# A change to a kernel

A Trainium2 kernel in Tile. Each change is traced through the code before it is run; then its result is given, and at the end why.

## The inputs

From the reference program:

~~~python
D_MODEL = 2048
BATCH = 1
SEQ = 512
DEPTH = 1
DEC_BATCH = 8
DEC_SEQ = 4
PAST_LEN = 2048
PAGE_SIZE = 128
RMS_EPS = 1e-6
MIX_WIDTH = D_MODEL
HGRN_EXPAND = 128
HGRN_VAL_WIDTH = MIX_WIDTH // 2
HGRN_HEADS = HGRN_VAL_WIDTH // HGRN_EXPAND
HGRN_DK = HGRN_EXPAND
HGRN_DV = HGRN_VAL_WIDTH // HGRN_HEADS
HGRN_KEY_WIDTH = HGRN_HEADS * HGRN_DK
HGRN_CHUNK = 16
SWA_WIDTH = MIX_WIDTH - HGRN_VAL_WIDTH
SWA_HEAD_DIM = 64
SWA_HEADS = SWA_WIDTH // SWA_HEAD_DIM
SWA_KV_HEADS = 2
SWA_GROUP = SWA_HEADS // SWA_KV_HEADS
SWA_KV_WIDTH = SWA_KV_HEADS * SWA_HEAD_DIM
SWA_WINDOW = 128
REL_BUCKETS = 32
REL_MAX_EXACT = REL_BUCKETS // 2
REL_MAX_DIST = 128
N_MEM = 256
MEM_HEADS = 4
MEM_HEAD_DIM = 128
MEM_WIDTH = MEM_HEADS * MEM_HEAD_DIM
FFN_HIDDEN = -(-8 * D_MODEL // (3 * 256)) * 256
IN_SIZES = (HGRN_KEY_WIDTH, HGRN_KEY_WIDTH, HGRN_VAL_WIDTH, HGRN_VAL_WIDTH,
            SWA_WIDTH, SWA_KV_WIDTH, SWA_KV_WIDTH)
IN_WIDTH = sum(IN_SIZES)
~~~

The reference program's inputs, by name, type and shape:

~~~text
x_prompt: float32 [1, 512, 2048]
x_sample: float32 [8, 4, 2048]
state_hgrn: float32 [1, 8, 8, 128, 128]
cache_swa_k: float32 [1, 8, 128, 2, 64]
cache_swa_v: float32 [1, 8, 128, 2, 64]
cache_mem_k: float32 [1, 8, 256, 4, 128]
cache_mem_v: float32 [1, 8, 256, 4, 128]
mem_prompt: float32 [1, 256, 2048]
norm_mix_w: float32 [1, 2048]
w_in: float32 [1, 2048, 5376]
hgrn_lb_logits: float32 [2, 1024]
hgrn_onorm_w: float32 [1, 128]
swa_sinks: float32 [1, 16]
rel_bias: float32 [32, 16]
w_out: float32 [1, 2048, 2048]
norm_xattn_w: float32 [1, 2048]
mem_norm_w: float32 [1, 2048]
w_mq: float32 [1, 2048, 512]
w_mk: float32 [1, 2048, 512]
w_mv: float32 [1, 2048, 512]
w_mo: float32 [1, 512, 2048]
norm_ffn_w: float32 [1, 2048]
w_gate: float32 [1, 2048, 5632]
w_up: float32 [1, 2048, 5632]
w_down: float32 [1, 5632, 2048]
norm_final_w: float32 [2048]
~~~

## The kernel

This version passes the check below. Parts that the changes do not touch are left out, as marked.

~~~python
import math
from collections import deque
from contextlib import ExitStack
from itertools import chain, count, cycle
import concourse.bass as bass
import concourse.tile as tile
from concourse import mybir
from concourse._compat import with_exitstack
F32 = mybir.dt.float32
F32R = mybir.dt.float32r
U8 = mybir.dt.uint8
AF = mybir.ActivationFunctionType
# ... lines 13 to 16 left out
P = 128
D = 2048
KD = D // P
TP = 512
DB, DS = 8, 4
TS = DB * DS
TT = TP + TS
# ... lines 24 to 27 left out
NM = 256
MH = 4
MW = MH * P
# ... lines 31 to 33 left out
WCH = 8
HALF = ((0, TT // 2), (TT // 2, TT))
XH = ((0, 256), (256, TT))
KORD = tuple(range(8, 16)) + tuple(range(8))
SPLIT = ALU.subtract
@with_exitstack
def hybrid_step(ctx: ExitStack, tc: tile.TileContext, a):
    nc = tc.nc
    dma = nc.sync.dma_start
    dma2 = nc.gpsimd.dma_start
    def pool(name, bufs=1, **kw):
        return ctx.enter_context(tc.tile_pool(name=name, bufs=bufs, **kw))
    cst = pool("cst")
    wst = pool("wst", bufs=2)
    big = pool("big")
    xn_ctx = ctx.enter_context(ExitStack())
    xnp = xn_ctx.enter_context(tc.tile_pool(name="xnp", bufs=1, side="right"))
    ps_acc = pool("ps_acc", bufs=2, space=PSUM)
    ps_s = pool("ps_s", space=PSUM)
    dpool = pool("dpool", space=DRAM)
    def ps(name, tag="t"):
        return ps_s.tile([P, 512], F32, tag=tag, name=name, bufs=2 if tag == "s" else 1)
    def acc_tile(name):
        return ps_acc.tile([P, 2, 512], F32, tag="acc", name=name)
# ... lines 58 to 65 left out
    def rsqrt(out, v, t, preload=True):
# ... lines 67 to 72 left out
        nc.vector.scalar_tensor_tensor(out, t, 1.5, out, ALU.add, ALU.mult)
    VEC, VT = {}, {}
    def load_vecs(rows_in, name, parts, eng):
        n = sum(x.shape[0] for _, x in parts)
        row = rows_in.tile([n, P], F32, name=name + "_row")
        r0 = 0
        for nm, src in parts:
            eng(row[r0 : r0 + src.shape[0], :], src)
            VEC[nm] = (name, r0)
            r0 += src.shape[0]
# ... lines 83 to 88 left out
    def vcol(nm, k):
        t, c = VEC[nm]
        return VT[t][:, c + k : c + k + 1]
# ... lines 92 to 94 left out
    def load_part(w, k0, n, n0, width=P):
        m = n * width
        raw = wst.tile([P, WCH * P], F32, tag="raw", name="wraw", bufs=3)
        src = w[k0 * P : (k0 + n) * P, n0 : n0 + width]
        dma(
            raw[:, :m].rearrange("p (k n) -> p k n", n=width),
            src.rearrange("(k p) n -> p k n", p=P),
        )
        hi = wst.tile([P, WCH * P], F32R, tag="hi", name="whi")
        lo = wst.tile([P, WCH * P], F32R, tag="lo", name="wlo")
        cs = [slice(j * width, (j + 1) * width) for j in range(n)]
        for s in cs if width == MW else (slice(0, m),):
            nc.scalar.copy(hi[:, s], raw[:, s])
            nc.vector.tensor_tensor(lo[:, s], raw[:, s], hi[:, s].bitcast(F32), SPLIT)
        return [(hi[:, s], lo[:, s]) for s in cs]
    def stream(w, kr0, chunks, n0, width=P):
        for c0, n in chunks:
            for j, part in enumerate(load_part(w, kr0 + c0, n, n0, width)):
                yield c0 + j, *part
    CK = ((8, 8), (0, 8))
    def gemm(acc, w, kr0, chunks, n0, xs, cols, parts=None):
        n = sum(c for _, c in chunks)
        for j, (k, hi, lo) in enumerate(parts or stream(w, kr0, chunks, n0)):
            xh, xl = xs[k][:2]
            for wt, xt, first, last in (
                (hi, xh, j == 0, False),
                (hi, xl, False, False),
                (lo, xh, False, j == n - 1),
            ):
                for i, (b, e) in enumerate(cols):
                    nc.tensor.matmul(
                        acc[:, i, : e - b], wt, xt[:, b:e], start=first, stop=last
                    )
    def halves(t):
        return t.rearrange("p (a c) -> p a c", a=2)
    def xgroups():
        out = []
        for g in range(4):
            xh = xnp.tile([P, 4, TT], F32R, tag=f"xh{g}", name=f"xh{g}")
            xl = xnp.tile([P, 4, TT], F32R, tag=f"xl{g}", name=f"xl{g}")
            out += [(xh[:, j], xl[:, j], xh, xl) for j in range(4)]
        return out
    R = big.tile([P, TT], F32, tag="R", name="R1")
# ... lines 138 to 140 left out
    xT_d = dpool.tile([P, KD, TT], F32, name="xT_d")
# ... lines 142 to 146 left out
    with tc.tile_pool(name="ini", bufs=1) as ini:
        load_vecs(ini, "vec0", [("mix", rows(a["norm_mix_w"]))], dma)
        relx = ini.tile([33, NH], F32, name="relx")
        nc.gpsimd.memset(relx[32:33], 1.0)
        dma2(relx[:32], a["rel_bias"])
        oh = ini.tile([33, 3 * P], F32, name="oh")
        dma2(oh, a["c_oh"])
# ... lines 154 to 157 left out
        dma(xsa, a["x_sample"].rearrange("b t d -> (b t) d"))
        for c in (2, 3, 0, 1):
            xas[c] = ini.tile([P, 4, DC], F32, name=f"xa{c}")
            dma(xas[c], xp[:, :, c * DC : (c + 1) * DC])
            if c == 2:
                first_w = stream(w_in, 0, CK, C_SK)
                first_part = next(first_w)
        pt = ps("xs_ps").rearrange("p (k t) -> p k t", k=KD)
        for k in range(KD):
            nc.tensor.transpose(pt[:, k], xsa[:, k * P : (k + 1) * P], ident[:TS, :TS])
        xss = ini.tile([P, KD, TS], F32, name="xss")
        nc.scalar.copy(xss, pt)
        dma2(xT_d[:, :, TP:], xss)
        xsw = ini.tile([P, KD, TS], F32, name="xsw")
        nc.vector.tensor_tensor(
            xsw, pt, vcols("mix", 0, KD)[:, :, None].to_broadcast([P, KD, TS]), ALU.mult
        )
        for g in (2, 3, 0, 1):
            _, _, xh, xl = xn1[4 * g]
            src = xsw[:, 4 * g : 4 * g + 4]
            nc.scalar.copy(xh[:, :, TP:], src)
            nc.vector.tensor_tensor(
                xl[:, :, TP:], src, xh[:, :, TP:].bitcast(F32), SPLIT
            )
        for n, k in enumerate(KORD):
            pt = ps("xt_ps", ("s", "s", "o")[n % 3])
            xa = xas[k // 4]
            for t in range(4):
                xt_ins = nc.tensor.transpose(
                    pt[:, t * P : (t + 1) * P], xa[:, t, (k % 4) * P : (k % 4 + 1) * P], ident
                )
            xh, xl = (x[:, :TP] for x in xn1[k][:2])
            xh_ins = nc.scalar.activation(xh, pt, AF.Copy, scale=vcol("mix", k))
            xl_ins = nc.vector.scalar_tensor_tensor(
                xl, pt, vcol("mix", k), xh.bitcast(F32), ALU.mult, SPLIT
            )
            xsp = ini.tile([P, TP], F32, tag="xsp", name="xsp", bufs=9)
            if n % 3 == 2:
                nc.vector.tensor_copy(xsp, pt)
            else:
                nc.scalar.copy(xsp, pt)
            spill = dma2(xT_d[:, k, :TP], xsp)
        def first_norm():
# ... lines 201 to 213 left out
            nc.vector.tensor_reduce(v1, ssp, AX.X, ALU.add)
            nc.vector.tensor_scalar(v1, v1, 1.0 / D, EPS, ALU.mult, ALU.add)
# ... lines 216 to 229 left out
            nc.vector.tensor_copy(R[:, :TP], pt)
            nc.vector.tensor_copy(R[:, TP:], pt2[:, :TS])
# ... lines 232 to 234 left out
        es_ = ini.tile([NH, 3 * P], F32, name="e_sb")
        nc.scalar.copy(es_, pe[:NH, : 3 * P])
        e_d = dpool.tile([NH, 3 * P], F32, name="e_d")
        dma2(e_d, es_)
        with tc.issue_after(xh_ins.ins), tc.issue_after(xl_ins.ins):
            first_norm()
        with tc.issue_after(spill.ins):
            mf = ini.tile([P, 8, P // 2], F32, name="mf")
            dma2(mf, a["c_masks"])
            nc.gpsimd.tensor_copy(masks, mf)
            load_vecs(
                ini,
                "vec1",
                [
                    ("xat", rows(a["norm_xattn_w"])),
                    ("mem", rows(a["mem_norm_w"])),
                    ("ffn", rows(a["norm_ffn_w"])),
                    ("fin", a["norm_final_w"].rearrange("(k p) -> k p", p=P)),
                    ("lb", rows(a["hgrn_lb_logits"])),
                    ("on", a["hgrn_onorm_w"]),
                ],
                dma2,
            )
    M = [big.tile([P, 4, TT], F32, tag=f"res{g}", name=f"mix{g}") for g in range(4)]
    def mixt(k):
        return M[k // 4][:, k % 4, :]
    def in_tile(n0, parts=None):
        acc = acc_tile("in_ps")
        gemm(acc, w_in, 0, CK, n0, xn1, HALF, parts)
        return acc[:, :, : TT // 2]
# ... lines 265 to 273 stand in the diff
            before = now
        yield from before
    wparts = parts_ahead()
    def add_in(name, n0, done):
        wants.extend((w_in, n0, k0, n, P) for k0, n in CK)
        def run():
            acc = acc_tile("in_ps")
            for j in range(KD):
                k, hi, lo = next(wparts)
                xh, xl = xn1[k][:2]
                for wt, xt, at in ((hi, xh, 0), (hi, xl, 1), (lo, xh, 2)):
                    for i, (b, e) in enumerate(HALF):
                        nc.tensor.matmul(
                            acc[:, i, : e - b], wt, xt[:, b:e],
                            start=j + at == 0, stop=j == KD - 1 and at == 2,
                        )
                    yield
            done(acc[:, :, : TT // 2])
            made.add(name)
        line.append(run())
    def draw(n):
        while n > 0 and line:
            try:
                next(line[0])
                n -= 1
            except StopIteration:
                line.popleft()
    def need(name):
        while name not in made:
            draw(1)
    HD = 64
    NB = TP // P
    def softmax(s, w, keys, n, pool_, tag):
        nm = pool_.tile([P, n], F32, tag=tag + "nm", name=tag + "nm", bufs=3)
        den = pool_.tile([P, n], F32, tag=tag + "den", name=tag + "den", bufs=3)
        nc.vector.tensor_reduce(nm, s[:, :, w], AX.X, ALU.max, negate=True)
# ... lines 310 to 319 left out
    hg_ctx = ExitStack()
    hg = hg_ctx.enter_context(tc.tile_pool(name="hg", bufs=1))
    hgs = hg_ctx.enter_context(tc.tile_pool(name="hgs", bufs=1))
    sc_ctx = ExitStack()
    sc = sc_ctx.enter_context(tc.tile_pool(name="swc", bufs=1))
    swp_ctx = ExitStack()
    sw = swp_ctx.enter_context(tc.tile_pool(name="swp", bufs=1))
    flip = sw.tile([P, P], F32, name="flip")
    dma2(flip, a["c_flip"])
    sinks = sw.tile([P, NH], F32, name="sinks")
    dma2(sinks, a["swa_sinks"].to_broadcast([P, NH]))
    kA = hg.tile([P, TT], F32, tag="q", name="kA")
    nc.vector.tensor_tensor(halves(kA), in_tile(C_SK, chain([first_part], first_w)), halves(R), ALU.mult)
    ksm = sc.tile([P, TS], F32, name="ksm")
    nc.scalar.copy(ksm, kA[:, TP:TT])
    vT = hg.tile([P, TT], F32, tag="vT", name="svT", bufs=2)
    nc.vector.tensor_tensor(halves(vT), in_tile(C_SV), halves(R), ALU.mult)
    krow, vrow = (hg.tile([P, NB, P], F32, tag=t, name=n) for t, n in (("kn", "krow"), ("vn", "vrow")))
    for dst, src in ((krow, kA), (vrow, vT)):
        pt = ps("v_ps")
        for b in range(NB):
            nc.tensor.transpose(pt[:, b * P : (b + 1) * P], src[:, b * P : (b + 1) * P], ident)
        nc.scalar.copy(dst, pt.rearrange("p (b d) -> p b d", b=NB))
    kz = sw.tile([P, KV, 2, TP], F32, name="kz")
# ... lines 344 to 352 left out
    dma2(kz[HD:, 0, 1], kz[:HD, 0, 0])
    dma2(kz[:HD, 1, 0], kz[HD:, 1, 1])
# ... lines 355 to 357 left out
    for kv in range(KV):
        c0 = HD * (1 + 2 * kv)
        nc.scalar.copy(vpad[:, :, c0 : c0 + HD], pv4[:, :, kv])
    for nm, x in (("p_swa_k", krow), ("p_swa_v", vrow)):
        dma2(a[nm][0, 0].rearrange("t v d -> t (v d)"), x[:, NB - 1])
    pn = ps("n_ps")
    nc.tensor.transpose(pn[:TS, P : 2 * P], kA[:, TP:TT], ident)
    nc.tensor.transpose(pn[:TS, 2 * P : 3 * P], vT[:, TP:TT], ident)
    knew = sc.tile([TS, P], F32, name="knew")
    nc.scalar.copy(knew, pn[:TS, P : 2 * P])
    vnew = sc.tile([P, 2, P], F32, name="vnew")
    nc.gpsimd.memset(vnew, 0.0)
    nc.scalar.copy(vnew[:TS, 0], pn[:TS, 2 * P : 3 * P])
# ... lines 371 to 373 left out
    def swa_tile(i):
        bias_of[i] = sw.tile([P, 2, 2 * P], F32, tag="bias", name="bias", bufs=2)
        src = e_d[:]
        dma2(
            bias_of[i],
            bass.AP(
                tensor=src.tensor, offset=src.offset + 2 * i * 3 * P,
# ... lines 381 to 383 left out
    def swa_q(i):
        def done(acc):
            nc.vector.scalar_tensor_tensor(
                halves(mixt(i)), acc, HD**-0.5, halves(R), ALU.mult, ALU.mult
            )
        add_in(("sq", i), C_SQ + i * P, done)
    def swa_scores(i, qb):
        kv, nk = i // 4, min(qb + 1, 2) * P
        k0 = (NB - 1 - qb) * P
        sp = ps("s_ps", "s")[:, : 2 * nk].rearrange("p (h k) -> p h k", h=2)
        nc.tensor.matmul(
            sp, mixt(i)[:, qb * P : (qb + 1) * P], kz[:, kv, :, k0 : k0 + nk],
# ... lines 396 to 401 left out
        nc.vector.tensor_tensor(s[:, :, keys], sp, bias_of[i][:, :, :nk], ALU.add)
        softmax(s, slice(0, nk + 1), keys, 2, sw, "w")
    def swa_turn(i, qb):
# ... lines 405 to 415 left out
        pT = sw.tile([P, 4, P], F32, tag="pT", name="pT", bufs=2)
        nc.scalar.copy(
# ... lines 418 to 420 left out
    def swa_values(i, qb):
        kv, nb = i // 4, min(qb + 1, 2)
        pT = p_of.pop((i, qb))
        if qb == 0:
            po_of[i] = ps("o_ps", "o")
        po = po_of[i]
        for j in range(2 * nb):
            kb, par = j // 2, j % 2
            v0 = HD * (1 + 2 * kv - par)
            nc.tensor.matmul(
                po[:, qb * P : (qb + 1) * P], vpad[:, qb - kb, v0 : v0 + P], pT[:, j],
                start=(j == 0), stop=(j == 2 * nb - 1),
            )
        if qb == NB - 1:
            nc.scalar.copy(mixt(8 + i)[:, :TP], po)
    eh = hg.tile([P, H, H], F32, name="eh")
    dma2(eh, a["c_eh"])
    m32 = hg.tile([TS, DB], F32, name="m32")
    dma2(m32, a["c_m32"])
    mq = hg.tile([P, DB, TS], F32, name="mq")
    dma2(mq, a["c_mq"])
# ... lines 442 to 453 left out
    nc.vector.tensor_scalar(hml, lb, -0.5, 0.5, ALU.mult, ALU.add)
    nc.vector.tensor_add(lb, lb, hml)
    onh = hg.tile([P, 1], F32, name="onh")
    nc.vector.tensor_scalar(onh, vcol("on", 0), 0.5, None, ALU.mult)
# ... lines 458 to 465 left out
    dma2(sel4, a["c_sel4"])
# ... lines 467 to 488 left out
        for nm, c0, done in (
            ("f", C_F, done_f), ("q", C_Q, done_q), ("v", C_I, done_v), ("g", C_G, done_g)
        ):
# ... lines 492 to 494 left out
    mem_ctx = ExitStack()
    keep = {}
    def others():
        yield from swa_sample()
        mkp = mem_ctx.enter_context(tc.tile_pool(name="mkp", bufs=1, side="right"))
        keep["kmT"] = mkp.tile([P, MH, NM], F32, name="kmT")
        keep["vm"] = mkp.tile([P, NMT, MW], F32, name="vm_")
        yield from memory_kv(keep["kmT"], keep["vm"])
    pieces = others()
    at = [None]
    def step(acc=None):
# ... lines 506 to 511 left out
    def add_mkv(nm):
        w = a[nm][0]
        wants.extend((w, 0, c, 2, MW) for c in range(0, KD, 2))
        def run():
# ... lines 516 to 519 left out
            for j in range(KD):
                k, hi, lo = next(wparts)
# ... lines 522 to 529 left out
    units = [(i, qb) for i in range(8) for qb in range(NB)]
# ... lines 531 to 556 left out
    def swa_sample():
# ... lines 558 to 563 left out
        ohs = sw.tile([34, DS, P + 4 * TS], F32, tag="t4", name="ohs")
# ... lines 565 to 602 left out
        qbd = sw.tile([P, DB, DS, 2, NH], F32, tag="t4", name="qbd")
        nc.gpsimd.memset(qbd, 0.0)
        for kv in range(KV):
            kr = slice(kv * HD, (kv + 1) * HD)
            for par in range(2):
                src = (sqs if kv == par else sqw)[kr, 4 * kv : 4 * kv + 4]
                src = src.rearrange("p i (j b t) -> p b j t i", b=2, t=DS)
# ... lines 610 to 620 left out
        for j2 in range(2):
            sp = ps("ss_ps", "s")[:, : 2 * (P + TS)].rearrange("p (j k) -> p j k", j=2)
# ... lines 623 to 644 left out
        pT = sw.tile([P, 2, 4, DS, 2, NH], F32, tag="t5", name="spT")
# ... lines 646 to 652 left out
        for w in range(2):
            yield
            po = ps("so_ps", "o")
# ... lines 656 to 665 left out
            for par in range(2):
                kv = par ^ w
# ... lines 668 to 678 left out
    NMT = NM // P
# ... lines 680 to 731 left out
    def hgrn_head(h):
# ... lines 733 to 746 left out
        for lv in range(8):
# ... lines 748 to 790 left out
            if lv == 2:
                tots = hgs.tile([P, DB], F32, tag="tots", name="tots")
                nc.vector.tensor_copy(tots, nt[:, TP // 4 : TT // 4])
            tot = nt
            draw(6)
        qm = hgs.tile([P, DB, TS], F32, tag="qm", name="qm")
        nc.gpsimd.tensor_tensor(
            qm, qp[:, None, TP:TT].to_broadcast([P, DB, TS]), mq, ALU.mult
        )
        need(("v", h))
        vT = heads_in["v"]
        vn = hg.tile([P, NB, P], F32, tag="vn", name="vn")
        kn = hg.tile([P, NB, P], F32, tag="kn", name="kn")
        pm = ps("hm_ps", "o")
        for j, dst, src in ((1, vn, vT), (0, kn, kp)):
            pt = ps("ht_ps")
            for b in range(NB):
                c = slice(b * P, (b + 1) * P)
                nc.tensor.transpose(pt[:, c], src[:, c], ident)
            nc.tensor.transpose(pm[:TS, j * P : (j + 1) * P], src[:, TP:TT], ident)
            nc.scalar.copy(dst, pt.rearrange("p (b t) -> p b t", b=NB))
            nc.scalar.copy(sn[:TS, j], pm[:TS, j * P : (j + 1) * P])
            draw(6)
# ... lines 814 to 822 left out
        for b in range(NB):
            c = slice(b * P, (b + 1) * P)
            nc.tensor.matmul(pk[:, c], kn[:, b], vn[:, b], start=True, stop=True)
        nc.vector.tensor_copy(S[:, 0], pk[:, :P])
        for b in range(1, NB):
            nc.vector.scalar_tensor_tensor(
                S[:, b], S[:, b - 1], tot[:, b : b + 1], pk[:, b * P : (b + 1) * P],
                ALU.mult, ALU.add,
            )
        dma2(a["p_state"][0, 0, h], S[:, NB - 1])
        po = ps("ho_ps", "s")
        for b in range(NB):
            c = slice(b * P, (b + 1) * P)
            nc.tensor.matmul(po[:, c], vn[:, b], A[:, b], start=(b == 0), stop=False)
        draw(4)
        for b in range(1, NB):
            c = slice(b * P, (b + 1) * P)
            nc.tensor.matmul(po[:, c], S[:, b - 1], qp[:, c], start=False, stop=(b == NB - 1))
# ... lines 841 to 850 left out
        nc.scalar.copy(os_, pos[:, :P])
        draw(5)
# ... lines 853 to 855 left out
        nc.scalar.activation(sq[:, :TP], po, AF.Square)
        nc.scalar.activation(sq[:, TP:], pst[:, :TS], AF.Square)
        o = mixt(h)
        nc.scalar.copy(o[:, :TP], po)
        nc.scalar.copy(o[:, TP:], pst[:, :TS])
        draw(6)
        for j in range(2):
# ... lines 863 to 868 left out
            nc.vector.tensor_tensor(
                s0[:, js], s0[:, js], pu.rearrange("p (b e) -> p b e", b=4), ALU.add
            )
            draw(6)
        dma2(a["s_state"][0, :, h].rearrange("b c e -> c b e"), s0)
        for c in (slice(0, TP), slice(TP, TT)):
# ... lines 875 to 879 left out
        need(("g", h))
# ... lines 881 to 883 left out
    while at[0] != ():
        step()
    kmT, vm_ = keep["kmT"], keep["vm"]
    hn = hg_ctx.enter_context(tc.tile_pool(name="hn", bufs=1))
    sel = hn.tile([P, H, P], F32, name="sel")
    dma2(sel, a["c_sel"])
# ... lines 890 to 892 left out
    def head_norms(r8):
        v8 = hn.tile([H, TT], F32, tag="v8", name="v8")
        nc.vector.tensor_scalar(v8, ss8, 1.0 / P, EPS, ALU.mult, ALU.add)
# ... lines 896 to 900 left out
    for g in (2, 3, 0, 1):
        for k in range(4 * g, 4 * g + 4):
            if k >= H:
                break
            x = mixt(k)
            r8 = r8s[int(k == H - 1)]
            for c in (slice(0, TP), slice(TP, TT)):
# ... lines 908 to 911 left out
        for j in range(0, 4, 2):
            _, _, xh, xl = xmix[4 * g]
            x = M[g][:, j : j + 2]
            nc.scalar.copy(xh[:, j : j + 2], x)
            nc.vector.tensor_tensor(
                xl[:, j : j + 2], x, xh[:, j : j + 2].bitcast(F32), SPLIT
            )
    X = [big.tile([P, 4, TT], F32, tag=f"res{g}", name=f"x{g}") for g in range(4)]
    def xt(k):
        return X[k // 4][:, k % 4, :]
    def sumsq(sq_sum, x, first, cols=slice(0, TT)):
        if first:
# ... lines 924 to 929 left out
    def split_w(x, k, nm, pair, cols=slice(0, TT)):
        xh, xl = pair[:2]
        nc.scalar.activation(xh[:, cols], x, AF.Copy, scale=vcol(nm, k))
        nc.vector.scalar_tensor_tensor(
            xl[:, cols], x, vcol(nm, k), xh[:, cols].bitcast(F32), ALU.mult, SPLIT
        )
    def norm_rows(out, sums):
        for (b, e), s in zip(HALF, sums):
# ... lines 938 to 940 left out
                nc.tensor.matmul(pt, ones, s[:, u], start=u == 0, stop=u == n - 1)
            v = small.tile([P, TT], F32, tag="nv", name="nv", bufs=1)[:, : TT // 2]
            nc.vector.tensor_scalar(v, pt, 1.0 / D, EPS, ALU.mult, ALU.add)
            t = small.tile([P, TT], F32, tag="sqt", name="nt", bufs=2)[:, : TT // 2]
            rsqrt(out[:, b:e], v, t)
    hg_ctx.close()
    post = pool("post")
    small = post
    w_out = a["w_out"][0]
    S2 = post.tile([P, TT], F32, tag="SS", name="S2")
    wo_ctx = ExitStack()
    wo = wo_ctx.enter_context(tc.tile_pool(name="wo", bufs=1))
    for o in KORD:
        xr = wo.tile([P, TT], F32, tag="xr", name="xr", bufs=2)
        dma2(xr, xT_d[:, o])
        acc = acc_tile("out_ps")
        gemm(acc, w_out, 0, CK, o * P, xmix, HALF)
        nc.vector.tensor_tensor(
            halves(xt(o)), acc[:, :, : TT // 2], halves(xr), ALU.add
        )
        sumsq(S2, xt(o), o == KORD[0])
    wo_ctx.close()
    xn2 = xgroups()
    for k in KORD:
        split_w(xt(k), k, "xat", xn2[k])
    R2 = big.tile([P, TT], F32, tag="R", name="R2")
    ox_ctx = ExitStack()
    oxp = ox_ctx.enter_context(tc.tile_pool(name="oxp", bufs=1))
    xa_ctx = ExitStack()
    xa = xa_ctx.enter_context(tc.tile_pool(name="xa", bufs=1))
# ... lines 971 to 981 stand in the diff
        den = xa.tile([P, n], F32, tag=tag + "d", name="xden", bufs=2)
        nc.vector.tensor_reduce(mx, sp, AX.X, ALU.max)
        nc.vector.tensor_scalar(mx, mx, -QS, None, ALU.mult)
        for j in range(n):
            nc.scalar.activation(
                p[:, j], sp[:, j], AF.Exp, bias=mx[:, j : j + 1], scale=QS,
                accum_out=den[:, j : j + 1],
            )
        nc.vector.reciprocal(den, den)
        for j in range(n):
            nc.vector.tensor_scalar(p[:, j], p[:, j], den[:, j : j + 1], None, ALU.mult)
    def put_ox(h, cols, src):
        for half, (b, e) in enumerate(HALF):
            c0, c1 = max(b, cols.start), min(e, cols.stop)
            if c0 < c1:
                xh, xl = (x[:, c0 - b : c1 - b] for x in ox[half][h])
                y = src[:, c0 - cols.start : c1 - cols.start]
                nc.scalar.copy(xh, y)
                nc.vector.tensor_tensor(xl, y, xh.bitcast(F32), SPLIT)
    mqx = xa.tile([P, DB, TS], F32, name="mqx")
    dma2(mqx, a["c_mq"])
# ... lines 1003 to 1022 stand in the diff
                nc.tensor.transpose(tp[:, hs], kn[:, hs], ident)
            kx = xa.tile([P, MH, P], F32, tag="kx", name="xkx", bufs=2)
            nc.scalar.copy(kx, tp.rearrange("p (h m) -> p h m", h=MH))
            return kx
        def scores(b, m, kx):
            for h in range(MH):
                nc.tensor.matmul(
                    sp[h * TS : (h + 1) * TS, m * P : (m + 1) * P], qms[:, h, b], kx[:, h],
                    start=(b == 0 and m == 0), stop=(b == DB - 1 and m == NMT - 1),
                    skip_group_check=True,
# ... lines 1033 to 1040 stand in the diff
                before = b, m, kx
        yield
        scores(*before)
        p_ = xa.tile([P, 1, NM], F32, tag="p", name="ps_", bufs=2)
        xsoftmax(p_, sp[:, None, :NM], 1, "y")
        yield
        tp = ps("xst_ps")
        for m in range(NMT):
            nc.tensor.transpose(
                tp[:, m * P : (m + 1) * P], p_[:, 0, m * P : (m + 1) * P], ident
            )
# ... lines 1052 to 1058 stand in the diff
                pm.rearrange("p m h r -> p (m h) r"),
                pT.rearrange("p m (h r) -> p (m h) r", h=MH),
# ... lines 1061 to 1072 stand in the diff
        os_ = xa.tile([P, P], F32, name="xos")
        nc.vector.tensor_copy(os_, po[:, :P])
        tp = ps("xot_ps")
        nc.tensor.transpose(tp[:, :P], os_, ident)
        for h in range(MH):
# ... lines 1078 to 1113 stand in the diff
        xsoftmax(p_, sp, 2, "x")
    def x_turn(h, half):
        tp, p_ = ps("xt_ps"), xp_of.pop((h, half))
        for m in range(NMT):
            for t in range(2):
                nc.tensor.transpose(
                    tp[:, (2 * m + t) * P : (2 * m + t + 1) * P],
                    p_[:, t, m * P : (m + 1) * P],
                    ident,
                )
        xpT_of[h, half] = pT = xa.tile([P, NMT, 2 * P], F32, tag="pT", name="pT", bufs=2)
        nc.scalar.copy(pT, tp.rearrange("p (m q) -> p m q", m=NMT))
    def x_values(h, half):
        po, pT = ps("xo_ps", "o"), xpT_of.pop((h, half))
        for m in range(NMT):
            nc.tensor.matmul(
                po[:, : 2 * P], vm_[:, m, h * P : (h + 1) * P], pT[:, m],
                start=(m == 0), stop=(m == NMT - 1),
            )
# ... lines 1133 to 1158 stand in the diff
    def group(p, tag, name, dt=F32, shape=(P, 4, TT)):
        return p.tile(list(shape), dt, tag=tag, name=name)
    def ops_tiles(p, tag, name):
        return group(p, tag, name, F32R, (P, KH, HT))
    def split(hi, lo, src):
        return (
            nc.scalar.copy(hi, src),
            nc.vector.tensor_tensor(lo, src, hi.bitcast(F32), SPLIT),
        )
    x3_d = dpool.tile([P, KD, TT], F32, name="x3_d")
    h_d = dpool.tile([P, FF // P, TT], F32, name="h_d")
    fops = {}
    def x_ops(n, q):
        fops[q] = [ops_tiles(xnp, f"x{c}{n}", q + c) for c in "hl"]
    x_ops(0, "B11")
    x_ops(1, "B21")
    def ffn_w(out, o, t):
        nc.scalar.activation(out, xt(o)[:, t], AF.Copy, scale=vcol("ffn", o))
# ... lines 1177 to 1191 stand in the diff
                    for wt, xt_, at in ((hi, xh, 0), (hi, xl, 1), (lo, xh, 2)):
                        nc.tensor.matmul(
                            acc[:, u, :HT], wt[:, s], xt_,
                            start=k + at == 0, stop=k == MH - 1 and at == 2,
                        )
# ... lines 1197 to 1260 stand in the diff
    ap_ctx.close()
    ox_ctx.close()
    w_gate, w_up, w_down = a["w_gate"][0], a["w_up"][0], a["w_down"][0]
    ws = pool("ws")
    raws = count()
    def unit(w1, w2, n0, m, ops, done, hook=None, loaded=None, summed=None):
        c = m * P
        n = w1.shape[1]
        def load(w):
            p = ws if next(raws) % 3 == 2 else ws0
            t = p.tile([P, 2 * WCH * P], F32, tag="raw", name="sraw")
            t = t.rearrange("p (k c) -> p k c", k=n)
            dma(t, w[:, :, n0 : n0 + 2 * c])
            return t[:, :, :c], t[:, :, c:]
        def comb(x, y, op):
            t = wst.tile([P, WCH * P], F32, tag="raw", name="scomb", bufs=3)
            t = t.rearrange("p (k c) -> p k c", k=n)
            return t, nc.gpsimd.tensor_tensor(t, x, y, op)
        A11, A21 = load(w1)
        A12, A22 = load(w2)
        if loaded:
            loaded()
        S1, _ = comb(A21, A22, ALU.add)
        S2, _ = comb(S1, A11, SPLIT)
        S3, last = comb(A21, A11, SPLIT)
        if summed:
            with tc.issue_after(last.ins):
                summed()
        for i, (q, src) in enumerate((
            ("B11", A11), ("B21", A12), ("T2", S2), ("T1", S1),
            ("T3", S3), ("B22", None), ("T4", A22),
        )):
            if src is None:
                src, _ = comb(A12, S2, SPLIT)
            hi = wst.tile([P, WCH * P], F32R, tag="hi", name="shi")
            lo = wst.tile([P, WCH * P], F32R, tag="lo", name="slo")
            hi, lo = (t.rearrange("p (k c) -> p k c", k=n) for t in (hi, lo))
            ins = split(hi, lo, src)
# ... lines 1299 to 1301 left out
            xh, xl = ops(q)
            if q == "T1":
                accs = [ps("s5_ps", "s")[:, :HT] for p in range(m)]
            else:
                acc = acc_tile("s_ps")
                accs = [acc[:, p, :HT] for p in range(m)]
            for p in range(m):
                s = slice(p * P, (p + 1) * P)
                for k in range(n):
                    for wt, xt_, at in ((hi, xh, 0), (hi, xl, 1), (lo, xh, 2)):
                        nc.tensor.matmul(
                            accs[p], wt[:, k, s], xt_[:, k],
                            start=k + at == 0, stop=k == n - 1 and at == 2,
                        )
            done(q, accs if q == "T1" else acc[:, :m, :HT])
    def add(out, x, y):
        nc.vector.tensor_tensor(out, x, y, ALU.add)
    def less(out, x, y):
        nc.vector.tensor_tensor(out, x, y, SPLIT)
    def gu_unit(w, n0, c, f, *more):
        def last(y, t):
            if f is not None:
                nc.vector.tensor_tensor(y, y, f[:, t], ALU.mult)
        def done(q, acc):
            c11, c12, c21, c22 = (c[:, i, t] for i in range(2) for t in (T0, T1))
            acc = acc[0] if q == "T1" else acc[:, 0]
            if q == "B11":
                nc.scalar.copy(c11, acc)
                nc.scalar.copy(c12, acc)
            elif q == "B21":
                add(c11, c11, acc)
            elif q == "T2":
                add(c12, c12, acc)
            elif q == "T1":
                held.append(acc)
                last(c11, T0)
            elif q == "T3":
                add(c21, c12, acc)
                add(c22, c12, acc)
                less(c22, c22, held[0])
            elif q == "B22":
                add(c12, c12, acc)
                less(c12, c12, held[0])
                last(c22, T1)
            else:
                last(c12, T1)
                add(c21, c21, acc)
                last(c21, T0)
        held = []
        unit(*w, n0, 1, fops.get, done, *more)
    DN = 4
    RING = [(xnp, t) for t in ("xl0", "xh1", "xl1", "xh3", "xl3", "xh2", "xl2")]
    ring = cycle(RING)
    NBLK = FF // P // (2 * DN)
    class Block:
        def __init__(self, f0):
            self.f0 = f0
            self.hA = group(xq, "q2", "hA")
            dma(self.hA, h_d[:, f0 : f0 + DN])
            self.ops = {}
        def load(self):
            self.hB = group(xnp, "xh0", "hB")
            dma(self.hB, h_d[:, self.f0 + DN : self.f0 + 2 * DN])
        def sources(self, i):
            b11, b12, b21, b22 = (x[:, :, t] for x in (self.hA, self.hB) for t in (T0, T1))
            sub = lambda o, x, y: nc.gpsimd.tensor_tensor(o, x, y, SPLIT)
            if i == 0:
                t1 = ws.tile([P, DN, HT], F32, tag="t1", name="t1")
                self.src = dict(B11=b11, B21=b21, T2=b11, T1=t1, T3=b12, B22=b22, T4=b21)
                sub(t1, b12, b11)
            elif i == 1:
                sub(b12, b12, b22)
            elif i == 2:
                sub(b11, b11, b12)
            else:
                sub(b21, b21, b11)
        def part(self, q):
            t = group(*next(ring), "d" + q, F32R, (P, 2, DN, HT))
            self.ops[q] = t[:, 0], t[:, 1]
            split(*self.ops[q], self.src[q])
# ... lines 1382 to 1388 left out
        def late(self, i):
            if 1 <= i <= 5:
                self.part(("T2", "T1", "T3", "B22", "T4")[i - 1])
# ... lines 1392 to 1394 left out
    def gu_rest(i):
        if i:
            n = (i - 1) // 2
            q = ("T3", "B22", "T4")[n]
            if i % 2:
                fops[q] = [
                    ops_tiles(*((big, f"res{3 - 2 * n - u}") if n < 2 else (xq, f"q{u}")), q)
# ... lines 1402 to 1404 left out
            if q == "T3":
                less(late[0][:, s], late[0][:, s], late[1][:, s])
            split(*(t[:, s] for t in fops[q]), late[n][:, s])
    for j in range(FF // P // 2):
        t = group(ws, "gu", "gu") if j % 2 or j == 0 else group(xq, "q2", "gu")
        g, u = t[:, :2], t[:, 2:]
        if j == 0:
            u = group(xq, "q2", "gu")[:, 2:]
        def gate(r):
            for _ in range(r):
# ... lines 1415 to 1417 left out
        def first_gate(i):
            if i == 2:
                norm_rows(R3, S3)
# ... lines 1421 to 1433 left out
        gu_unit(wu, 2 * j * P, u, None, *((blk.early, blk.load, summed) if end else () if j else (first_gate,)))
        for t in (T0, T1):
            nc.vector.tensor_tensor(u[:, :, t], u[:, :, t], g[:, :, t], ALU.mult)
        dma2(h_d[:, 2 * j : 2 * j + 2], u)
    load_rsqrt()
    XG = tuple((big, f"res{3 - n}") for n in range(4))
    AG = ((xq, "q0"), (xq, "q1"), (ws, "gu"))
    AQ = ("B11", "T2", "T1", "T3")
    sums = []
    def load_x():
        for o4 in range(KD // 4):
            X[o4] = group(*XG[o4], f"x3{o4}")
            dma(X[o4], x3_d[:, 4 * o4 : 4 * o4 + 4])
            if o4 < 3:
                t = group(*AG[o4], "sums", F32, (P, 4, 2, HT))
                sums.append({q: t[:, i] for i, q in enumerate(AQ)})
            else:
                tags = ((post, "sqt"), (post, "sqt"), (post, "nv"), (big, "R"))
                sums.append({
                    q: p.tile([P, 2, HT], F32, tag=t, name="sums", bufs=1 + (t == "sqt"))
                    for q, (p, t) in zip(AQ, tags)
# ... lines 1455 to 1466 left out
    def down_unit(b, o4, blk, *more):
        def done(q, acc):
            x = X[o4]
            x11, x12, x21, x22 = (x[:, 2 * i : 2 * i + 2, t] for i in range(2) for t in (T0, T1))
            y = dict(sums[o4], B21=x11, B22=x12, T4=x21)[q]
            for y, acc in zip((y[:, 0], y[:, 1]), acc) if q == "T1" else ((y, acc),):
                if b == 0 and q in AQ:
                    nc.scalar.copy(y, acc)
                else:
                    add(y, y, acc)
            if b == NBLK - 1 and o4 == KD // 4 - 1:
                for n in dict(B21=(0,), T2=(1,), T1=(2, 4), T3=(5,), B22=(3, 7), T4=(6,)).get(q, ()):
                    x_sum(o4, n, nc.gpsimd if n in (0, 4, 7) else nc.vector)
# ... lines 1480 to 1488 left out
    def last_h(i):
        if i == 2:
            hh, hl = group(xnp, "xh0", "hh", F32R), group(xq, "q2", "hl", F32R)
            hp.extend((hh[:, j], hl[:, j]) for j in range(nf))
        if i > 1 and i % 2 == 0 and i // 2 <= nf // 2:
            hr = ws.tile([P, 2, TT], F32, tag="t1", name="hr")
# ... lines 1495 to 1498 left out
    for b in range(NBLK):
        for o4 in range(KD // 4):
# ... lines 1501 to 1511 left out
            elif o4 and b == NBLK - 1:
                def late(i, o4=o4):
# ... lines 1514 to 1524 left out
    for half, (b0, e0) in enumerate(XH):
# ... lines 1526 to 1539 left out
        before = None
        for o in range(KD):
# ... lines 1542 to 1552 left out
            before = (o, xw)
# ... lines 1554 to 1673 left out
~~~

## The check

Each version is built for the chip and then run in the instruction-level simulator with its race detector on. The run must end, and the outputs must be finite and agree with the reference within bounds. A version can fail by a data race, a semaphore race, a deadlock, NaN or inf, wrong values, a read of memory that it has not written, or a refusal by the build. The simulator fills memory that was never written with NaN and refuses most reads of bytes that still belong to an earlier tile. Tile gives a tile its slot at its first write; tiles of one tag take their slots in the order in which the code first writes them, while other ready work may be reordered; a deadlock over slots is found when the kernel is built.

## Change 1, to the kernel above

~~~diff
--- before.py
+++ after.py
@@ -265,9 +265,14 @@
     line = deque()
     wants = deque()
     made = set()
-    def parts_ahead():
+    def parts_ahead(late=None):
         before = []
-        while wants:
+        for i in count():
+            if i == late:
+                yield from before
+                before = []
+            if not wants:
+                break
             w, n0, k0, n, width = wants.popleft()
             now = [(k0 + j, *p) for j, p in enumerate(load_part(w, k0, n, n0, width))]
             yield from before
@@ -971,11 +976,8 @@
     w_mq, w_mo = a["w_mq"][0], a["w_mo"][0]
     QS = P**-0.5
     ox = [
-        [
-            [p.tile([P, TT // 2], F32R, name=f"ox{c}{h}") for c in "hl"]
-            for h in range(MH)
-        ]
-        for p in (xa, oxp)
+        [[oxp.tile([P, TT // 2], F32R, name=f"ox{c}{h}") for c in "hl"] for h in range(MH)]
+        for _ in range(2)
     ]
     def xsoftmax(p, sp, n, tag):
         mx = xa.tile([P, n], F32, tag=tag + "m", name="xmx", bufs=2)
@@ -1003,20 +1005,17 @@
     def xsample(qs):
         ck = a["cache_mem_k"][0].rearrange("b (t p) h d -> p b t (h d)", p=P)
         cv = a["cache_mem_v"][0].rearrange("b (t p) h d -> p b t (h d)", p=P)
-        vs = [
-            xnp.tile([P, 2, NMT, MW], F32, tag=t, name="xvs") for t in ("xh2", "xl2", "xh3", "xl3")
-        ]
-        for j, v in enumerate(vs):
-            dma2(v, cv[:, 2 * j : 2 * j + 2])
+        def load(src, b):
+            t = xa.tile([P, NMT, MW], F32, tag="kv", name="xkv", bufs=3)
+            dma2(t, src[:, b])
+            return t
         sp = ps("xss_ps", "s")
         qms = xa.tile([P, MH, DB, TS], F32, name="xqm")
         for h in range(MH):
             nc.gpsimd.tensor_tensor(
                 qms[:, h], qs[:, h, None].to_broadcast([P, DB, TS]), mqx, ALU.mult
             )
-        def turned(b, m):
-            kn = xa.tile([P, MW], F32, tag="kn", name="xkn", bufs=4)
-            dma(kn, ck[:, b, m])
+        def turned(kn):
             tp = ps("xk_ps")
             for h in range(MH):
                 hs = slice(h * P, (h + 1) * P)
@@ -1033,8 +1032,9 @@
                 )
         before = None
         for b in range(DB):
+            ks = load(ck, b)
             for m in range(NMT):
-                kx = turned(b, m)
+                kx = turned(ks[:, m])
                 yield
                 if before:
                     scores(*before)
@@ -1052,7 +1052,7 @@
         pT = xa.tile([P, NMT, P], F32, tag="pT", name="pTs", bufs=2)
         nc.scalar.copy(pT, tp[:, : NMT * P].rearrange("p (m q) -> p m q", m=NMT))
         yield
-        po = ps("xso_ps", "o")
+        po = ps("xso_ps", "s")
         for b in range(DB):
             pm = xa.tile([P, NMT, MH, TS], F32, tag="pm", name="xpm", bufs=2)
             nc.gpsimd.tensor_tensor(
@@ -1061,12 +1061,13 @@
                 mqx[:, b, None, :].to_broadcast([P, NMT * MH, TS]),
                 ALU.mult,
             )
+            vs = load(cv, b)
             for m in range(NMT):
                 for h in range(MH):
                     nc.tensor.matmul(
                         po[h * TS : (h + 1) * TS, :P],
                         pm[:, m, h],
-                        vs[b // 2][:, b % 2, m, h * P : (h + 1) * P],
+                        vs[:, m, h * P : (h + 1) * P],
                         start=(b == 0 and m == 0), stop=(b == DB - 1 and m == NMT - 1),
                     )
             yield
@@ -1078,36 +1079,34 @@
             put_ox(h, slice(TP, TT), tp[:, h * TS : (h + 1) * TS])
     qx = {}
     qs = xa.tile([P, MH, TS], F32, name="qs")
-    def add_mq(h):
+    def add_mq(h, half):
         wants.extend((w_mq, h * P, k0, n, P) for k0, n in CK)
+        b0, e0 = XH[half]
         def run():
-            acc = acc_tile("mq_ps")
+            acc = acc_tile("mq_ps")[:, 0, : e0 - b0]
             for j in range(KD):
                 k, hi, lo = next(wparts)
-                xh, xl = xn2[k][:2]
+                xh, xl = (x[:, b0:e0] for x in xn2[k][:2])
                 for wt, xt_, at in ((hi, xh, 0), (hi, xl, 1), (lo, xh, 2)):
-                    for i, (b, e) in enumerate(HALF):
-                        nc.tensor.matmul(
-                            acc[:, i, : e - b], wt, xt_[:, b:e],
-                            start=j + at == 0, stop=j == KD - 1 and at == 2,
-                        )
+                    nc.tensor.matmul(
+                        acc, wt, xt_, start=j + at == 0, stop=j == KD - 1 and at == 2
+                    )
                     yield
-            if h == 0:
+            if h + half == 1 and half:
                 norm_rows(R2, [S2[:, None, b:e] for b, e in HALF])
-            qx[h] = xa.tile([P, TT], F32, tag="qx", name="qx", bufs=2)
-            nc.vector.tensor_tensor(
-                halves(qx[h]), acc[:, :, : TT // 2], halves(R2), ALU.mult
-            )
-            nc.scalar.copy(qs[:, h], qx[h][:, TP:])
-            made.add(("mq", h))
+            q = xa.tile([P, XH[1][1] - XH[1][0]], F32, tag="qx", name="qx", bufs=3)
+            qx[h, half] = q[:, : e0 - b0]
+            nc.vector.tensor_tensor(qx[h, half], acc, R2[:, b0:e0], ALU.mult)
+            if half:
+                nc.scalar.copy(qs[:, h], q[:, 2 * P :])
+            made.add(("mq", h, half))
         line.append(run())
     xp_of, xpT_of = {}, {}
     def x_scores(h, half):
-        b0 = XH[half][0]
         sp = ps("xs_ps", "s").rearrange("p (t m) -> p t m", t=2)
         for t in range(2):
             nc.tensor.matmul(
-                sp[:, t], qx[h][:, b0 + t * P : b0 + (t + 1) * P], kmT[:, h],
+                sp[:, t], qx[h, half][:, t * P : (t + 1) * P], kmT[:, h],
                 start=True, stop=True,
             )
         xp_of[h, half] = p_ = xa.tile([P, 2, NM], F32, tag="p", name="p", bufs=2)
@@ -1133,26 +1132,25 @@
         b0 = XH[half][0]
         put_ox(h, slice(b0, b0 + 2 * P), po[:, : 2 * P])
     wparts = parts_ahead()
-    for h in range(MH):
-        add_mq(h)
-    units = [(h, half) for h in range(MH) for half in range(2)]
+    units = [(h, half) for half in (1, 0) for h in range(MH)]
+    for u in units:
+        add_mq(*u)
     pieces = xsample(qs)
-    for n, u in enumerate(units + [None]):
-        if u:
-            need(("mq", u[0]))
+    def x_more(n):
+        for _ in range(n):
+            next(pieces, None)
+    for n, u in enumerate(units):
+        need(("mq", *u))
         if n:
             x_turn(*units[n - 1])
-        if u:
-            draw(2)
-            x_scores(*u)
-        draw(9)
-        for _ in range(2 if n >= 6 else 0):
-            next(pieces, None)
+            draw(4)
+        x_scores(*u)
+        draw(14)
         if n:
             x_values(*units[n - 1])
-        draw(8)
-        for _ in range(2 if n >= 6 else 0):
-            next(pieces, None)
+        for _ in range(6 if n >= MH - 1 else 0):
+            x_more(1)
+            draw(5)
     HT = TT // 2
     KH = KD // 2
     T0, T1 = slice(0, HT), slice(HT, TT)
@@ -1177,15 +1175,12 @@
     def ffn_w_less(out, o, t, y):
         nc.vector.scalar_tensor_tensor(out, xt(o)[:, t], vcol("ffn", o), y, ALU.mult, SPLIT)
     S3 = [post.tile([P, 2, HT], F32, tag=t, name=t) for t in ("SS", "SW")]
-    def add_mo(i, half, first, done, kept=None):
-        if kept is None:
-            wants.append((w_mo, 2 * i * P, 0, MH, 2 * P))
+    def add_mo(i, half, done=None):
         def run():
+            if i not in mo_w:
+                mo_w[i] = [next(wparts) for _ in range(MH)]
             acc = acc_tile("mo_ps")
-            ws_ = []
-            for k in range(MH):
-                _, hi, lo = kept[k] if kept else next(wparts)
-                ws_.append((k, hi, lo))
+            for k, hi, lo in mo_w[i]:
                 xh, xl = ox[half][k]
                 for u in range(2):
                     s = slice(u * P, (u + 1) * P)
@@ -1197,64 +1192,64 @@
                         yield
             x = X[i // 2][:, 2 * i % 4 : 2 * i % 4 + 2, (T0, T1)[half]]
             nc.vector.tensor_tensor(x, x, acc[:, :, :HT], ALU.add)
-            if first:
+            if i == 0:
                 nc.scalar.activation(S3[half], x, AF.Square)
             else:
                 t = post.tile([P, 2, HT], F32, tag="sqt", name="sqt", bufs=2)
                 nc.scalar.activation(t, x, AF.Square)
-                nc.vector.tensor_add(S3[half], S3[half], t)
-            done(i, ws_)
+                nc.gpsimd.tensor_add(S3[half], S3[half], t)
+            if done:
+                done(i)
         line.append(run())
-    last_w = {}
-    def b_parts(i, ws_):
+    mo_w, late, before = {}, [], []
+    def t_parts(i, ts):
+        for q, t in zip(("T1", "T2"), ts):
+            split(*(t[:, i] for t in fops[q]), t)
+    def ffn_parts(i):
+        b12, b22, t4 = (t[:, i] for t in late)
+        ffn_w(b12, 2 * i, T1)
+        ffn_w(b22, 2 * i + 1, T1)
         for u, q in enumerate(("B11", "B21")):
             o = 2 * i + u
-            x = xt(o)[:, T0]
             hi, lo = (t[:, i] for t in fops[q])
             ffn_w(hi, o, T0)
             nc.vector.scalar_tensor_tensor(
-                lo, x, vcol("ffn", o), hi.bitcast(F32), ALU.mult, SPLIT
-            )
-        if i >= KH - 2:
-            last_w[i] = ws_
-    wparts = parts_ahead()
-    for i in range(KH):
-        add_mo(i, 0, i == 0, b_parts)
-    while line:
-        draw(7)
-        next(pieces, None)
-    for _ in pieces:
-        pass
-    xa_ctx.close()
-    mem_ctx.close()
-    xq = ctx.enter_context(tc.tile_pool(name="xq", bufs=1, side="right"))
-    ws0 = ctx.enter_context(tc.tile_pool(name="ws0", bufs=2, side="right"))
-    late = [group(xq, f"q{n}", f"f{n}", F32, (P, KH, HT)) for n in range(3)]
-    ap_ctx = ExitStack()
-    ap = ap_ctx.enter_context(tc.tile_pool(name="ap", bufs=2))
-    def t_parts(i, ts):
-        for q, t in zip(("T1", "T2"), ts):
-            split(*(t[:, i] for t in fops[q]), t)
-    x_ops(2, "T1")
-    x_ops(3, "T2")
-    before = []
-    def t_late(i, _):
-        b12, b22, t4 = (t[:, i] for t in late)
-        t1, t2 = (ap.tile([P, HT], F32, tag=t, name=t) for t in ("t1", "t2"))
-        ffn_w(b12, 2 * i, T1)
-        ffn_w(b22, 2 * i + 1, T1)
+                lo, xt(o)[:, T0], vcol("ffn", o), hi.bitcast(F32), ALU.mult, SPLIT
+            )
+        t1 = ap.tile([P, HT], F32, tag="t1", name="t1", bufs=2)
+        t2 = ap.tile([P, HT], F32, tag="t2", name="t2")
         ffn_w_less(t1, 2 * i, T0, b12)
         nc.gpsimd.tensor_tensor(t2, b22, t1, ALU.add)
         ffn_w_less(t4, 2 * i + 1, T0, t2)
         if before:
             t_parts(*before.pop())
         before.append((i, (t1, t2)))
-        if i == KH - 1 or i < KH - 2 and i % 2 == 0:
-            dma2(x3_d[:, 2 * (i & ~1) : 2 * (i & ~1) + 4], X[i // 2])
-    wparts = parts_ahead()
-    order = (KH - 2, KH - 1, *reversed(range(KH - 2)))
-    for i in order:
-        add_mo(i, 1, i == order[0], t_late, last_w.get(i))
+        if i % 2:
+            dma2(x3_d[:, 2 * i - 2 : 2 * i + 2], X[i // 2])
+    for i in range(KH):
+        wants.append((w_mo, 2 * i * P, 0, MH, 2 * P))
+    wparts = parts_ahead(late=2)
+    add_mo(0, 1)
+    add_mo(1, 1)
+    x_turn(*units[-1])
+    while next(pieces, 0) is None:
+        pass
+    draw(14)
+    x_values(*units[-1])
+    xa_ctx.close()
+    mem_ctx.close()
+    xq = ctx.enter_context(tc.tile_pool(name="xq", bufs=1, side="right"))
+    late += [group(xq, f"q{n}", f"f{n}", F32, (P, KH, HT)) for n in range(3)]
+    ws0 = ctx.enter_context(tc.tile_pool(name="ws0", bufs=2, side="right"))
+    ap_ctx = ExitStack()
+    ap = ap_ctx.enter_context(tc.tile_pool(name="ap", bufs=1))
+    add_mo(0, 0, ffn_parts)
+    add_mo(1, 0, ffn_parts)
+    for i in range(2, KH):
+        add_mo(i, 1)
+        add_mo(i, 0, ffn_parts)
+    x_ops(2, "T1")
+    x_ops(3, "T2")
     while line:
         draw(1)
     t_parts(*before.pop())
~~~

### Trace

1. The diff, hunk by hunk.
 - `parts_ahead(late=None)`: at trip `late` the held part is yielded before the next load. Touches wst tags "raw", "hi", "lo".
 - `ox`: both halves now come from `oxp`, with names `ox{c}{h}` and no tag.
 - `xsample`: cache rows go through `load`, xa tag "kv", bufs=3; xnp's xh2, xl2, xh3, xl3 and tag "kn" are no longer used.
 - `po` of the sample moves from tag "o" to "s".
 - `add_mq(h, half)`: one bank of acc, 288 or 256 columns, "qx" bufs=3.
 - Unit loop: half 1 of all heads first, sample pieces from n=3.
 - `add_mo`/`ffn_parts`: both halves share `mo_w[i]`; the S3 addition moves to gpsimd; `ap` has bufs=1.

2. `parts_ahead`. With `late=None`, `i == late` is never true, so the old order stays. With late=2, the first `next` loads part 0, yields nothing, loads part 1 and yields part 0. `add_mo(0, 1)` takes four entries. `add_mo(1, 1)` resumes, reaches i=2 and takes part 1, with nothing loaded. "hi" and "lo" have two slots, both held by `mo_w[0]` and `mo_w[1]`. Part 2 is loaded only when `add_mo(2, 1)` starts, after (0,0) and (1,0) in `line`. Part 3 follows into part 1's slot, then part 2 is yielded. In a middle trip, (5,1) loads part 6 over part 4 after (4,0) was emitted. At (7,1) `wants` is empty, the loop breaks and part 7 comes out of `yield from before`. Slots hold.

3. `add_mq`. Sixteen weight entries per unit, three matmuls each, 48 yields. XH[1] is (256, 544), so `acc` has 288 fp32 columns, 1152 bytes of a 2 KiB bank. `if h + half == 1 and half:` holds only for (0, 1), the first unit, so R2 is written before its first read. `q[:, 2 * P :]` is columns 512 to 544, which are the 32 sample columns. `x_scores` reads columns 0 to 256 of `qx[h, half]`, written in both cases.

4. Is `qs` complete before `xsample` reads it? Pieces start at n=3, after `need(("mq", 3, 1))`; the first four units are half 1, so all four `qs[:, h]` are written. Closed.

5. Sample count. Sixteen yields for keys, one before the last scores, one after the softmax, one after pT, eight for values: 27, and call 28 finishes. Trips n=3 to 7 make 30 calls. Call 18 (n=5) writes `p_`, call 19 (n=6) reads it. Sample scores keep one "s" bank from n=3 to n=5, leaving the second for `x_scores`, which softmax reads at once. Sample `po` holds one "s" bank from call 20 (n=6) to call 28 (n=7); `x_scores(7)` takes the other, and `x_values` keeps "o". Tile's slots come from a free pool, so one long holder does not block the other slot.

6. "kv": `src[:, b]` is [P, 2, 512], 4096 bytes per partition, matching the tile. `ks[:, m]` gives 512 columns to `turned`, `vs[:, m, ...]` the same to the values. Each is written by its DMA before the read, and each dies within its b. Closed.

7. `ox`. The new line is `[[oxp.tile([P, TT // 2], F32R, name=f"ox{c}{h}") for c in "hl"] for h in range(MH)]` with `for _ in range(2)`. The pool is `tc.tile_pool(name="oxp", bufs=1)`. Before, the equal names stood in two pools, `xa` and `oxp`. Now `ox[0][0][0]` and `ox[1][0][0]` are both "oxh0" in one pool. Do they share a slot? Tile's default tag is the tile's name, and tiles of one tag share `bufs` slots. Within one half the eight names differ, so eight slots; across the halves each name occurs twice, so two tiles have one slot.

8. Do both live at once? First `put_ox` is for unit (0, 1), cols 256 to 512. HALF is (0, 272), (272, 544). Half 0 gives c0=256, c1=272, so `nc.scalar.copy(xh, y)` writes `ox[0][0]` columns 256 to 272 and that tile takes the slot. Half 1 gives 272 to 512, and the first write of `ox[1][0]` needs the same slot. The slot is freed only after the last accessor of `ox[0][0]`. Those are the writes of unit (0, 0) and the matmuls `xh, xl = ox[half][k]` of `add_mo(i, 0)` for i from 0 to 7.

9. Could the scheduler run those first? `add_mo(0, 1)` and `add_mo(1, 1)` precede every `add_mo(i, 0)` and take `acc_tile("mo_ps")`; tiles of tag "acc" are first written in code order. The matmuls into the first of these read `ox[1][k]`, beginning with `ox[1][0]`. So: `ox[1][0]` waits for release of `ox[0][0]`; that release waits for `add_mo(0, 0)`; its acc waits behind the acc of `add_mo(0, 1)`, whose first matmul waits for `ox[1][0]`. Also, `add_mo(2, 1)` stands before `add_mo(2, 0)`, so the cycle recurs later. Reordering does not break it. It is a cycle over slots, found when the kernel is built.

10. Does the slot rule leave a doubt? Repeating tiles elsewhere carry an explicit tag even where it equals the name, such as `tag="qm", name="qm"`; this neither shows nor excludes a unique slot for an untagged repeat. `xas[c]` and the old `ox` used distinct names per pool, which agrees with sharing by name.

11. Remaining places. `x_ops(2, "T1")` and `x_ops(3, "T2")` run before the final `while line`, so `fops` is filled before `t_parts`. `late` is filled by `late += [...]` before `ffn_parts` is drawn, because `draw(14)` meets only (0,1) and (1,1). `nc.gpsimd.tensor_add(S3[half], S3[half], t)` has SBUF operands only; the Trainium skill's PSUM page bars GpSimd only from PSUM. `ffn_parts(i)` reads both halves of X, and (i,1) precedes (i,0) in `line`. `while next(pieces, 0) is None` ends on 0.

12. Space. xa loses 8704 (ox) and 8192 ("kn") bytes, gains 12288 ("kv") and loses 896 ("qx"). With shared slots oxp does not grow. No space fault follows from these lines.

13. Weighing. Weights, halves, sample interleaving and PSUM tags close. The one fault met is the `ox` pair on one slot per name in `oxp`, a cycle on every schedule. It should appear at the build as a deadlock over slots; the doubt left is whether an untagged repeat of a name gets its own slot.

Verdict before the run: it deadlocks (chance of passing: 22 in 100).

### Result

The version deadlocked.

~~~text
DeadlockException: Deadlock detected!
Tile oxh0_10089 (needed by I-10320, InstTensorCopy from kernel.py::1001) is waiting for a slot of tag 'oxh0' (without tag= or offset=, a tile's tag is its name) of pool 'oxp' (bufs=1); all of that tag's slots are held by oxh0_10081.
Tile xo_ps_10406 (needed by I-10407, InstMatmult from kernel.py::1128) is waiting for a slot of tag 'o' of pool 'ps_s' (bufs=1); all of that tag's slots are held by xo_ps_10315.
Tile pT_10624 (needed by I-10625, InstTensorCopy from kernel.py::1124) is waiting for a slot of tag 'pT' (without tag= or offset=, a tile's tag is its name) of pool 'xa' (bufs=2); all of that tag's slots are held by pT_10373, pT_10464.
Tile xkv_10828 (needed by I-10829, InstDMACopy from kernel.py::1010) is waiting for a slot of tag 'kv' of pool 'xa' (bufs=3); all of that tag's slots are held by xkv_10668, xkv_10708, xkv_10742.
Tile xk_ps_10670 (needed by I-10671, InstMatmult from kernel.py::1022) is waiting for a slot of tag 't' of pool 'ps_s' (bufs=1); all of that tag's slots are held by xt_ps_10619.
Tile whi_11337 (needed by I-11339, InstTensorCopy from kernel.py::107) is waiting for a slot of tag 'hi' of pool 'wst' (bufs=2); all of that tag's slots are held by whi_11163, whi_11169.
Tile wraw_11500 (needed by I-11501, InstDMACopy from kernel.py::99) is waiting for a slot of tag 'raw' of pool 'wst' (bufs=3); all of that tag's slots are held by wraw_11335, wraw_11341, wraw_11420.
If the tiles on a line above must be live at the same time, raise bufs= for their tag or give some of them another tag.
  line 1665, in kernel: with tile.TileContext(nc) as tc:
~~~

## Trying a fix

Steps 7 to 9 found it: `oxh0_10081` holds tag 'oxh0' of 'oxp' (bufs=1), and `oxh0_10089`, needed by I-10320, waits. The repair must give each half its own slot; naming by half does so for all eight repeated names. The other printed waits are likely consequences.

~~~diff
--- before.py
+++ after.py
@@ -977,6 +977,6 @@
     QS = P**-0.5
     ox = [
-        [[oxp.tile([P, TT // 2], F32R, name=f"ox{c}{h}") for c in "hl"] for h in range(MH)]
-        for _ in range(2)
+        [[oxp.tile([P, TT // 2], F32R, name=f"ox{c}{half}{h}") for c in "hl"] for h in range(MH)]
+        for half in range(2)
     ]
     def xsoftmax(p, sp, n, tag):
~~~

Sixteen distinct names give sixteen slots, so no half waits for the other. `oxp` grows by 8704 bytes to 17408 per partition. The printed pools with `xq`, `ws0` and `ap` then come to about 209344 of about 212,800 bytes, which leaves little for `cst`. Tag "t2" has one slot, but the readers of its old tile do not depend on the new one, so reordering can free it. Space is the main risk. Chance of passing: 82 in 100.

The patched version passed the check.

The run confirms that separate names per half remove the deadlock and that the whole change then passes, though the patched version was not run on a chip. It also bears out that the single slot of "t2" can be freed. It does not confirm the 209344 bytes, a sum that leaves out whatever the left-out lines allocate. The patch cures the fault and adds no order. It gives up 8704 bytes per partition of `oxp`, and no part of the change.

## Why change 1 failed

The rule that decides the case comes from the message: without `tag=` or `offset=`, a tile's tag is its name, and one tag in a pool with `bufs=1`, whose tiles pass no `bufs=` of their own, has one slot. Before the change the equal names stood in two pools, `for p in (xa, oxp)`, so each tile had its own slot.

On a chip. The build stops while the instructions are being ordered, so no program exists and nothing reaches a chip.

The trace in hindsight. Steps 7 to 9 decided the case, and they hold.

Step 12's counts hold for the failing version, where shared names leave `oxp` at eight slots. In the patched version it has sixteen, 8704 bytes per partition more, and the build still finds room.

Step 10's doubt, whether an untagged repeat of a name gets its own slot, is settled by the message: it shares. The patched version keeps the rest of the change, so the closings of the other steps are not contradicted by its run.

To carry over. When tiles without `tag=` or `offset=` come to stand in one pool, check whether any names coincide, and whether more tiles of one name than the tag's `bufs` (the pool's, where the tiles pass none) must be live together.
